# A change to a kernel

A Trainium2 kernel in raw Bass. Each change is traced through the code before it is run; then its result is given, and at the end why.

## The inputs

From the reference program:

~~~python
D_MODEL = 1024
BATCH = 1
SEQ = 256
DEPTH = 1
DEC_BATCH = 8
DEC_SEQ = 1
PAST_LEN = 2048
PAGE_SIZE = 128
GDN_HEADS = 4
GDN_DK = 128
GDN_DV = 128
CONV_WIDTH = 4
GDN_CHUNK = 64
MLA_HEADS = 4
MLA_NOPE = 128
MLA_ROPE = 64
MLA_V = 128
MLA_Q_RANK = 384
MLA_KV_RANK = 256
ROPE_THETA = 10000.0
Q_BLOCK = 128
MLA_SCALE = (MLA_NOPE + MLA_ROPE) ** -0.5
MEM_TOKENS = 256
X_HEADS = 4
X_HEAD_DIM = D_MODEL // X_HEADS
N_EXPERTS = 32
TOP_K = 4
D_FF = D_MODEL
SWIGLU_LIMIT = 7.0
SWIGLU_ALPHA = 1.702
NORM_EPS = 1e-6
GDN_QK_W = GDN_HEADS * GDN_DK
GDN_V_W = GDN_HEADS * GDN_DV
CONV_CH = 2 * GDN_QK_W + GDN_V_W
MLA_OUT_W = MLA_HEADS * MLA_V
MIX_WIDTH = GDN_V_W + MLA_OUT_W
IN_SPLITS = (CONV_CH, GDN_V_W, GDN_HEADS, GDN_HEADS, MLA_Q_RANK, MLA_KV_RANK, MLA_ROPE)
IN_COLS = CONV_CH + GDN_V_W + 2 * GDN_HEADS + MLA_Q_RANK + MLA_KV_RANK + MLA_ROPE
kernel_name = 'hybrid_gdn_mla_xmem_moe_step'
~~~

The reference program's inputs, by name, type and shape:

~~~text
x_prompt: float32 [1, 256, 1024]
x_sample: float32 [8, 1, 1024]
state_gdn: float32 [1, 8, 4, 128, 128]
state_conv: float32 [1, 8, 3, 1536]
cache_latent: float32 [160, 1, 128, 256]
cache_krope: float32 [160, 1, 128, 64]
page_table: int32 [8, 16]
cache_mem_k: float32 [1, 8, 256, 4, 256]
cache_mem_v: float32 [1, 8, 256, 4, 256]
mem_prompt: float32 [1, 256, 1024]
norm_mix: float32 [1, 1024]
w_in: float32 [1, 1024, 2760]
conv_w: float32 [1, 4, 1536]
a_log: float32 [1, 4]
dt_bias: float32 [1, 4]
gdn_norm: float32 [1, 128]
q_norm: float32 [1, 384]
w_uq: float32 [1, 384, 4, 192]
kv_norm: float32 [1, 256]
w_uk: float32 [1, 256, 4, 128]
w_uv: float32 [1, 256, 4, 128]
w_out: float32 [1, 1024, 1024]
norm_x: float32 [1, 1024]
mem_norm: float32 [1, 1024]
w_xq: float32 [1, 1024, 1024]
w_xk: float32 [1, 1024, 1024]
w_xv: float32 [1, 1024, 1024]
w_xo: float32 [1, 1024, 1024]
norm_ffn: float32 [1, 1024]
w_router: float32 [1, 1024, 32]
b_router: float32 [1, 32]
w_e1: float32 [1, 32, 1024, 2048]
b_e1: float32 [1, 32, 2048]
w_e2: float32 [1, 32, 1024, 1024]
b_e2: float32 [1, 32, 1024]
norm_final: float32 [1024]
~~~

## The kernel

This version passes the check below. Parts that the changes do not touch are left out, as marked.

~~~python
import numpy as np
import concourse.bass as bass
from concourse import mybir
F32 = mybir.dt.float32
BF16 = mybir.dt.bfloat16
I32 = mybir.dt.int32
ALU = mybir.AluOpType
ACT = mybir.ActivationFunctionType
AX = mybir.AxisListType.X
P = 128
D = 1024
KD = D // P
SEQ, DEC = 256, 8
TOK = SEQ + DEC
NT = 3
ROWS = (P, P, DEC)
# ... lines 17 to 19 left out
CB = CONV // P
# ... lines 21 to 24 left out
QR, KVR, ROPE, NOPE = 384, 256, 64, 128
QK = NOPE + ROPE
PAST, PAGE = 2048, 128
# ... lines 28 to 30 left out
MEM = 256
NE, TOPK = 32, 4
SLOTS = 64
EPS = 1e-6
NEG = -1e30
LEVELS = 6
C_ID, C_ONE, C_TRI, C_BLK, C_LVL = 0, 128, 256, 384, 512
C_BEF = C_LVL + LEVELS * P
C_CAUS = C_BEF + P
C_IOTA = C_CAUS + P
# ... lines 41 to 48 left out
ARENA = 45680
CACHED = (PAST // P) * (KVR + ROPE)
AT_WIN, AT_HEADS, AT_HIST = 0, 22528, 44032
V_CONV, V_MIX, V_MEM, V_X, V_FFN, V_Q, V_GDN, V_ALL = 0, 48, 56, 64, 72, 80, 83, 84
# ... lines 53 to 69 left out
    half = ROPE // 2
    freq = (1.0 / (np.float32(10000.0) ** (np.arange(half, dtype=np.float32) / np.float32(half)))).astype(np.float32)
    for t in range(NT):
        pos = (t * P + r if t < 2 else np.full(P, PAST)).astype(np.float32)
# ... lines 74 to 79 left out
    sel = np.repeat(np.tile(np.eye(NE, dtype=np.float32), (3, 1)), SLOTS, axis=1)
# ... lines 81 to 83 left out
        self.sem, self.n = sem, 0
    def link(self, eng, ins):
        self.n += 1
        ins.then_inc(self.sem, 1)
        eng.wait_ge(self.sem, self.n)
class Arena:
    def __init__(self, tensor, at):
        self.tensor, self.at = tensor, at
    def take(self, shape, dt=F32):
# ... lines 93 to 102 left out
def rep(ap, shape):
    return ap.unsqueeze(len(ap.shape)).broadcast_to(shape)
def rep1(ap, shape):
    return ap.unsqueeze(1).broadcast_to(shape)
def cols(t):
    return slice(t * P, t * P + ROWS[t])
def build(nc, x_prompt, x_sample, state_gdn, state_conv, cache_latent, cache_krope, page_table,
# ... lines 110 to 115 left out
    def sem(name, lasting=False):
        s = nc.alloc_semaphore(name)
        if not lasting:
            recent.append(s)
        return s
# ... lines 121 to 127 left out
    vec = keep("vec", [P, V_ALL])
    res = keep("res", [P, NT, D])
    xnT = keep("xnT", [P, KD, TOK])
    arena = keep("arena", [P, ARENA])
    small = keep("small", [P, 64])
    ps = nc.alloc_psum_tensor("ps", [P, 8, 512], F32)
    def c_(at, n=P, rows=P):
        return cst[0:rows, at:at + n]
    ident = c_(C_ID)
    dve_chain, act_chain, pool_chain = (Chain(sem(n, True)) for n in ("dve_steps", "act_steps", "pool_steps"))
# ... lines 138 to 142 left out
    const_loaded, x_loaded, vec_loaded = sem("const_loaded"), sem("x_loaded", True), sem("vec_loaded")
# ... lines 144 to 148 left out
    def norm_steps(tag, src, tiles, gain_at, ready, ready_at, at, dst=None, kept=None, banks=range(8)):
        squared, varied, rooted, scaled = (sem(f"{tag}_{n}") for n in ("squared", "varied", "rooted", "scaled"))
        turned, emptied = sem(f"{tag}_turned"), sem(f"{tag}_emptied")
        place_of = Arena(arena, at)
        junk = place_of.take([P, D])
# ... lines 154 to 156 left out
        def squares(act):
            act.wait_ge(ready, ready_at)
            for t in tiles:
                act_chain.link(act, nc.scalar.activation(junk[0:ROWS[t], :], src[0:ROWS[t], t, :], ACT.Square,
                                                        accum_out=small[0:ROWS[t], t:t + 1]))
            nc.scalar.copy(small[:, 3:4], small[:, 3:4]).then_inc(squared, 1)
            act.wait_ge(varied, 1)
            nc.scalar.activation(small[:, 4:4 + n], small[:, 4:4 + n], ACT.Sqrt).then_inc(rooted, 1)
# ... lines 165 to 169 left out
        def scale(dve, i):
            t, place = tiles[i], i % 2 if kept is None else i
            if i >= 2 and kept is None:
                dve.wait_ge(turned, 2 * (i - 1))
            nc.vector.tensor_scalar(xs[0:ROWS[t], place, :], src[0:ROWS[t], t, :], small[0:ROWS[t], 8 + t:9 + t], None, ALU.mult).then_inc(scaled, 1)
# ... lines 175 to 184 left out
        def take_out(dve, i):
            r = ROWS[tiles[i]]
            for j in range(2):
                dve.wait_ge(turned, 2 * i + j + 1)
                nc.vector.tensor_tensor(dst[:, 4 * j:4 * j + 4, cols(tiles[i])],
                                        ps[:, banks[(2 * i + j) % nb], :].rearrange("p (k n) -> p k n", k=4)[:, :, 0:r],
                                        rep(vec[:, gain_at + 4 * j:gain_at + 4 * j + 4], [P, 4, r]), ALU.mult).then_inc(emptied, 1)
        return squares, factors, scale, turn, take_out
    def normed_transposed(tag, src, tiles, *rest_of, **named):
        squares, factors, scale, turn, take_out = norm_steps(tag, src, tiles, *rest_of, **named)
        with nc.Block() as block:
            @block.scalar
            def _(act):
                squares(act)
            @block.vector
            def _(dve):
                factors(dve)
                scale(dve, 0)
                for i in range(len(tiles)):
                    if i + 1 < len(tiles):
                        scale(dve, i + 1)
                    take_out(dve, i)
            @block.tensor
            def _(pe):
                for i in range(len(tiles)):
                    turn(pe, i)
    with nc.Block() as block:
        squares, factors, scale, turn, take_out = norm_steps("mix", res, (0, 1, 2), V_MIX, x_loaded, 32, AT_HEADS, banks=range(6))
# ... lines 213 to 232 left out
        def _(pe):
            pe.wait_ge(const_loaded, 16)
            pe.wait_ge(vec_loaded, 7 * 16)
            pe.transpose(ps[:, 7, 0:V_ALL], vrow[:, :], c_(C_ID, V_ALL, V_ALL)).then_inc(vec_turned, 1)
            for i in range(NT):
                turn(pe, i)
# ... lines 239 to 259 left out
    sig = heads.take([P, CB, TOK])
    yT = xnT
    AT_SLOTS = 2 * CACHED
# ... lines 263 to 265 left out
    S = keepers.take([P, H, P])
# ... lines 267 to 428 left out
        half = ROPE // 2
# ... lines 430 to 440 left out
    for _ in range(2):
# ... lines 442 to 468 left out
        def _(pool):
            pool.wait_ge(ml["idx"], 1)
            for b in range(2):
                load_sequence(pool, b)
# ... lines 473 to 513 left out
                nc.vector.tensor_copy(krT[0:ROPE, cols(t)], ps[0:ROPE, 2 * t + 1, 2 * P:2 * P + r]).then_inc(ml["moved"], 1)
# ... lines 515 to 665 left out
        def _(sp):
            sp.dma_start(alog[:, :], a_log[0].partition_broadcast(P)).then_inc(decay_loaded, 16)
            sp.dma_start(dtb[:, :], dt_bias[0].partition_broadcast(P)).then_inc(decay_loaded, 16)
            sp.wait_ge(g1["rows_made"], 1)
            sp.dma_start(st[:, :, :], state_gdn[0].rearrange("b h k v -> k (b h) v")).then_inc(state_loaded, 16)
        @block.gpsimd
        def _(pool):
            load_sequence(pool, 2)
# ... lines 674 to 948 left out
        def _(pool):
            for k in range(STEP_SCAN):
                sampled_pool(pool, k)
# ... lines 952 to 986 left out
        def _(act):
            for k in range(STEP_SCAN, STEP_HEAD):
                sampled_act(act, k)
        @block.gpsimd
        def _(pool):
            for k in range(STEP_SCAN, STEP_HEAD):
                sampled_pool(pool, k)
# ... lines 994 to 1046 left out
    AT_WK, AT_MEMT, AT_MV, AT_WOUT, AT_WV, AT_WXQ, AT_WXO = 0, 8192, 10240, 12288, 20480, 28672, 36864
    AT_QX, AT_MKT = AT_WOUT + 3 * D, AT_WOUT + 3 * D + KD * TOK
    weight = lambda at: Arena(arena, at).take([P, KD, D])
    wk, wv, wout, wxq, wxo = (weight(at) for at in (AT_WK, AT_WV, AT_WOUT, AT_WXQ, AT_WXO))
    memt = Arena(arena, AT_MEMT).take([P, 2, D])
    mem_loaded, wkv_loaded, wout_loaded, wxq_loaded, wxo_loaded = (
        sem(n, True) for n in ("mem_loaded", "wkv_loaded", "wout_loaded", "wxq_loaded", "wxo_loaded"))
# ... lines 1054 to 1058 left out
        link = lambda ins: dve_chain.link(dve, ins)
# ... lines 1060 to 1069 left out
        place = Arena(arena, AT_SLOTS)
        osq01, sig01 = place.take([P, 2 * H, P]), place.take([P, 2, H * P])
        @block.sync
        def _(sp):
            load_w_out(sp, 0)
            store(sp, gdn_prompt[0, 0].rearrange("h k v -> k h v"), S[:, :, :])
            sp.wait_ge(sm["updated"], H)
            store(sp, gdn_sample[0].rearrange("b h k v -> k (b h) v"), st[:, :, :])
        @block.scalar
        def _(act):
            nc.scalar.activation(sig01, rest[:, 0:2, Z0:Z0 + H * P], ACT.Sigmoid).then_inc(gn["sig"], 1)
            for k in range(STEP_HEAD, STEP_REST):
                sampled_act(act, k)
        @block.gpsimd
        def _(pool):
            for k in range(STEP_HEAD, STEP_REST):
                sampled_pool(pool, k)
# ... lines 1087 to 1147 left out
        place = Arena(arena, AT_HEADS)
        osq, sig = place.take([P, H, P]), place.take([P, 1, H * P])
        o3 = otok[:, :, :, :].rearrange("p t h n -> p (t h) n")
        @block.sync
        def _(sp):
            load_w_out(sp, 1)
            sp.wait_ge(sa["pv_done"], DEC)
            sp.dma_start(memt, mem_prompt[0].rearrange("(t p) d -> p t d", p=P)).then_inc(mem_loaded, 16)
            sp.dma_start(wk, w_xk[0].rearrange("(k p) n -> p k n", p=P)).then_inc(wkv_loaded, 16)
        @block.gpsimd
        def _(pool):
            for k in range(STEP_REST, STEPS):
                sampled_pool(pool, k)
        @block.scalar
        def _(act):
            nc.scalar.activation(sig, rest[:, 2:3, Z0:Z0 + H * P], ACT.Sigmoid).then_inc(gn["sig"], 1)
            act.wait_ge(gn["var"], 1)
            nc.scalar.activation(gw[:, 1, :], gw[:, 1, :], ACT.Sqrt).then_inc(gn["root"], 1)
            for k in range(STEP_REST, STEPS):
                sampled_act(act, k)
# ... lines 1168 to 1182 left out
        def _(pe):
            pe.wait_ge(gn["ready"], 1)
            for t in range(NT):
                for h in range(H):
                    r = ROWS[t]
                    last = pe.transpose(ps[:, t, h * P:h * P + r], otok[0:r, t, h, :], c_(C_ID, r, r))
                last.then_inc(gn["turned"], 1)
            for k in range(STEP_REST, STEPS):
                sampled_pe(pe, k)
    clear_semaphores()
    jn = {n: sem("join_" + n) for n in ("turned", "max", "exp", "coef", "coef_turned", "ready", "summed", "out_ready", "out", "y")}
    place = Arena(arena, AT_HEADS)
    m8 = place.take([DEC, 4, 32])
    l8 = place.take([DEC, 4, 32])
    own, top, tot = (place.take([DEC, H]) for _ in range(3))
    coef8 = place.take([DEC, 4, 32])
    part = place.take([DEC, 4, H])
# ... lines 1200 to 1228 left out
        nc.scalar.activation(part, part, ACT.Exp, scale=MLA_SCALE)
        nc.scalar.activation(own, own, ACT.Exp, scale=MLA_SCALE).then_inc(jn["exp"], 1)
    def join_weights(dve):
        link = lambda ins: dve_chain.link(dve, ins)
# ... lines 1233 to 1259 left out
    def no_more(engine, stage=None):
        pass
    def add_projection(tag, src, w, loaded, at, sync, vector, tensor=no_more, scalar=no_more):
        made = sem(f"{tag}_made")
        with nc.Block() as block:
            @block.sync
            def _(sp):
                sync(sp)
            @block.scalar
            def _(act):
                scalar(act)
# ... lines 1271 to 1310 left out
    squares, factors, scale, turn, take_out = norm_steps("mem", memt, (0, 1), V_MEM, mem_loaded, 16, AT_WXO + KD * MEM, dst=memT, banks=(5, 6))
# ... lines 1312 to 1317 left out
        if stage in (2, 3):
# ... lines 1319 to 1338 left out
    oxT = xnT
    G = 4
# ... lines 1341 to 1344 left out
    squares, factors, scale, turn, take_out = norm_steps("x", res, (0, 1, 2), V_X, x_loaded, 64, AT_WOUT, banks=(6, 7))
# ... lines 1346 to 1380 left out
        def _(act):
            squares(act)
# ... lines 1383 to 1397 left out
    RING = 12
# ... lines 1399 to 1403 left out
    def fill(sp, n, e):
        s, x = n % RING, n % 2
        if n < 16:
            k = n // 2
            src = w_e1[0, bass.ds(e + x, 1), k * P:(k + 1) * P, :].rearrange("a p n -> (a p) n")
            sp.dma_start(ring[s], src).then_inc(full[s], 16)
        else:
            k = 2 * ((n - 16) // 2)
            src = w_e2[0, bass.ds(e + x, 1), k * P:(k + 2) * P, :].rearrange("a (k p) n -> p (a k) n", p=P)
# ... lines 1413 to 1416 left out
    X_SCALE = XD ** -0.5
    cx = {n: sem("cross_" + n) for n in ("q_made", "q_moved", "scored", "max", "exp", "probs", "turned", "pt_ready", "out", "out_moved")}
    with nc.Block() as block:
        @block.sync
        def _(sp):
            sp.dma_start(wxo, w_xo[0].rearrange("(k p) n -> p k n", p=P)).then_inc(wxo_loaded, 16)
            for n in range(2):
                fill(sp, n, 0)
# ... lines 1425 to 1453 left out
        def _(act):
# ... lines 1455 to 1458 left out
            for h in range(H):
                act.wait_ge(cx["max"], h + 1)
                for i in (2 * h, 2 * h + 1):
                    last = nc.scalar.activation(scx[:, i, :], ps[:, 4 + h, (i % 2) * MEM:(i % 2 + 1) * MEM], ACT.Exp,
                                                bias=small[:, 30 + i:31 + i], scale=X_SCALE, accum_out=small[:, 38 + i:39 + i])
                last.then_inc(cx["exp"], 1)
        @block.vector
        def _(dve):
# ... lines 1467 to 1473 left out
            for h in range(H):
# ... lines 1475 to 1477 left out
                total = small[:, 38 + 2 * h:40 + 2 * h]
# ... lines 1479 to 1492 left out
    sx = {n: sem("scross_" + n) for n in ("q_ready", "turned", "moved_act", "moved_dve", "scored", "max", "exp", "probs", "p_turned", "pt_ready",
                                          "out", "o_moved", "o_turned", "o_done")}
    with nc.Block() as block:
        @block.sync
        def _(sp):
            for n in (2, 3):
                fill(sp, n, 0)
            for b in range(G):
                sp.wait_ge(sx["scored"], b + 1)
                sp.dma_start(Kx[:, b], cache_mem_k[0, G + b].rearrange("(s p) h n -> p s (h n)", p=P)).then_inc(kx_loaded[b], 16)
            sp.wait_ge(sx["out"], 1)
            sp.dma_start(Vx, cache_mem_v[0, G:2 * G].rearrange("b (s p) h n -> p b s (h n)", p=P)).then_inc(vx_loaded, 16)
# ... lines 1505 to 1513 stand in the diff
            for g in range(2):
                for b in range(G):
                    n = g * G + b
                    pe.wait_ge(kx_loaded[b], 16 * (g + 1))
# ... lines 1518 to 1563 left out
        def _(dve):
# ... lines 1565 to 1569 left out
            for g in range(2):
# ... lines 1571 to 1581 left out
                nc.vector.tensor_scalar(pS[:, :], pS[:, :], small[:, 48:49], None, ALU.mult).then_inc(sx["probs"], 1)
                dve.wait_ge(sx["p_turned"], g + 1)
                nc.vector.tensor_copy(pST[:, :, :].rearrange("p s n -> p (s n)"), ps[:, 5, 0:2 * P]).then_inc(sx["pt_ready"], 1)
                dve.wait_ge(sx["o_turned"], g + 1)
                for h in range(H):
                    src = ps[:, 2 + h // 2, :].rearrange("p (k b n) -> p k b n", k=4, b=G)[:, 2 * (h % 2):2 * (h % 2) + 2, :, h]
# ... lines 1588 to 1743 stand in the diff
        eng.wait_ge(free[23 % RING], it * 2 + 2)
    def n_rounds(eng):
        return eng.value_load(rounds[0:1, 0:1], min_val=1, max_val=MAXR)
    def last_pair(eng):
        return eng.value_load(rounds[0:1, 1:2], min_val=PAIRS - 1, max_val=MAXR * PAIRS - 1)
# ... lines 1749 to 1754 stand in the diff
                after = sp.snap(((it + 1) % PAIRS) * 2)
                for n in range(RING, FILLS):
                    sp.wait_ge(free[n % RING], it * 2 + 1)
                    fill(sp, n, e)
                for n in range(RING):
                    sp.wait_ge(free[n % RING], it * 2 + 2)
# ... lines 1761 to 1766 left out
        def _(pe):
            def gather(done):
# ... lines 1769 to 1776 left out
            def expert_bias(it, a, banks):
                mine = pick[:, bass.ds(pe.snap((it % PAIRS) * P), P)] if type(it) is not int else pick[:, 0:P]
                for i, bank in enumerate(banks):
                    pe.matmul(ps[:, bank, :], mine, b1[:, a + i * 512:a + (i + 1) * 512], start=True, stop=True)
            def hidden(it, k):
# ... lines 1782 to 1784 left out
                for c in range(4):
                    for x in range(2):
# ... lines 1787 to 1789 left out
                        if c == 3:
                            last.then_inc(free[n % RING], 1)
            def start_hidden(it):
                expert_bias(it, 0, range(4))
                pe.wait_ge(lp["xe_ready"], it + 1)
# ... lines 1795 to 1800 stand in the diff
            def output(it):
                pe.wait_ge(lp["act"], it + 1)
                for k in range(KD):
                    last = pe.transpose(ps[:, 6 + k // 4, (k % 4) * P:(k % 4 + 1) * P], lin[:, k * P:(k + 1) * P], ident)
                last.then_inc(lp["a_turned"], 1)
                pe.wait_ge(lp["gt_ready"], it + 1)
# ... lines 1807 to 1821 left out
            def combine(it):
                pe.wait_ge(lp["y_act"], it + 1)
                pe.wait_ge(lp["y_dve"], it + 1)
                for t in range(2):
                    for c in range(2):
                        pe.matmul(ps[:, COMBINE_BANKS[2 * t + c], :], gT[:, t, :], ye[:, c * 512:(c + 1) * 512],
                                  start=True, stop=True).then_inc(lp["combined"], 1)
                pe.wait_ge(lp["added"], it * ADDS + (ADDS + 1))
                for j in range(4):
# ... lines 1831 to 1840 stand in the diff
                for k in range(2, KD):
                    hidden(it, k)
                after = pe.snap(it + 1)
                pe.wait_ge(lp["added"], it * ADDS + ADDS)
                gather(after)
                pe.wait_ge(lp["xe_ready"], it + 2)
# ... lines 1847 to 1858 left out
        def _(act):
            def pair(it):
                act.wait_ge(lp["gt_turned"], it + 1)
                nc.scalar.copy(gT[:, 0:2, :], ps[:, 4, 0:2 * P].rearrange("p (t n) -> p t n", t=2))
                nc.scalar.copy(gT[:, 2, 0:DEC], ps[:, 4, 2 * P:2 * P + DEC]).then_inc(lp["gt_ready"], 1)
                act.wait_ge(lp["glu"], it + 1)
                nc.scalar.activation(sg[:, :], glu[:, :], ACT.Sigmoid, scale=1.702).then_inc(lp["sig"], 1)
                act.wait_ge(lp["a_turned"], it + 1)
# ... lines 1867 to 1889 stand in the diff
                    last = nc.vector.tensor_tensor(xe[:, 4 * j:4 * j + 4, :], ps[:, 6 + j, :].rearrange("p (k n) -> p k n", k=4),
                                                   rep(vec[:, V_FFN + 4 * j:V_FFN + 4 * j + 4], [P, 4, P]), ALU.mult)
                last.then_inc(lp["xe_ready"], 1)
            def activation(it):
                wait_hidden(dve, it)
                hid = ps[:, 0:4, :].rearrange("p c (n j) -> p c n j", j=2)
                nc.vector.tensor_scalar(glu[:, :].rearrange("p (c n) -> p c n", c=4), hid[:, :, :, 0], 7.0, None, ALU.min).then_inc(lp["glu"], 1)
                nc.vector.tensor_scalar(lin[:, :].rearrange("p (c n) -> p c n", c=4), hid[:, :, :, 1], 7.0, -7.0, ALU.min, ALU.max).then_inc(lp["clipped"], 1)
                dve.wait_ge(lp["clipped"], it + 1)
                nc.vector.scalar_tensor_tensor(lin[:, :], lin[:, :], 1.0, glu[:, :], ALU.add, ALU.mult).then_inc(lp["joined"], 1)
# ... lines 1900 to 1902 left out
            def add_outputs(it):
# ... lines 1904 to 1907 left out
                for t in range(2):
                    for c in range(2):
                        i = 2 * t + c
                        dve.wait_ge(lp["combined"], it * ADDS + (i + 1))
                        a = res[:, t, c * 512:(c + 1) * 512]
# ... lines 1913 to 1922 stand in the diff
                tables(after)
                activation(it)
                expert_input(after)
# ... lines 1926 to 1933 left out
    with nc.Block() as block:
        place = Arena(arena, AT_MOE)
        nf, junk = place.take([P, D]), place.take([P, D])
# ... lines 1937 to 1947 left out
        def _(act):
            for t in range(NT):
                act_chain.link(act, nc.scalar.activation(junk[0:ROWS[t], :], res[0:ROWS[t], t, :], ACT.Square, accum_out=small[0:ROWS[t], t:t + 1]))
            nc.scalar.copy(small[:, 3:4], small[:, 3:4]).then_inc(fn["sq"], 1)
            act.wait_ge(fn["var"], 1)
            nc.scalar.activation(small[:, 4:7], small[:, 4:7], ACT.Sqrt).then_inc(fn["root"], 1)
# ... lines 1954 to 1962 left out
                nc.vector.scalar_tensor_tensor(a, a, small[0:ROWS[t], 8 + t:9 + t], nf[0:ROWS[t], :], ALU.mult, ALU.mult).then_inc(fn["done"], 1)
# ... lines 1964 to 1982 left out
~~~

## The check

Each version is built for the chip and then run in the instruction-level simulator with its race detector on. The run must end, and the outputs must be finite and agree with the reference within bounds. A version can fail by a data race, a semaphore race, a deadlock, NaN or inf, wrong values, a read of memory that it has not written, or a refusal by the build. The simulator fills memory that was never written with NaN and refuses most reads of bytes that still belong to an earlier tile. The race detector takes semaphore waits and drains, with what follows from them, as order. Queue order serves between TensorE's matmuls and transposes, except in the row-tile case below; on another engine it does not order a compute instruction's write after an earlier compute instruction's read, whatever the distance. It also counts as data races, when nothing orders them, two engines on one PSUM bank and 32-partition quadrant, reads included; two matmuls from different row tiles of one tiling mode into one bank and quadrant; and two Pool instructions in which different Q7 cores both read or both write the same 16 partitions, the cores being counted from each operand's start partition. A wait on an engine's compute instruction covers its earlier compute instructions. Most reads of SBUF or PSUM bytes last written under another tensor's name are refused, padding included.

## Change 1, to the kernel above

~~~diff
--- before.py
+++ after.py
@@ -1505,9 +1505,6 @@
             for b in range(G):
                 sp.wait_ge(sx["scored"], G + b + 1)
                 fill(sp, 4 + b, 0)
-            sp.wait_ge(sx["out"], 2)
-            for n in range(8, RING):
-                fill(sp, n, 0)
         @block.tensor
         def _(pe):
             pe.wait_ge(sx["q_ready"], 1)
@@ -1588,156 +1585,63 @@
                     last = nc.vector.tensor_copy(oxT[:, 2 * h:2 * h + 2, SEQ + g * G:SEQ + (g + 1) * G], src)
                 last.then_inc(sx["o_done"], 1)
     early_moe = Arena(arena, AT_WXQ)
+    XPARTS = 3
+    MAXR = -(-TOK // SLOTS)
+    PAIRS = NE // 2
+    QROWS = 32 * (XPARTS - 1) + DEC
     b1 = early_moe.take([3 * NE, 3 * D], BF16)
     pick = early_moe.take([3 * NE, NE * SLOTS], BF16)
     wr = early_moe.take([P, KD, NE])
     br = early_moe.take([P, NE])
-    AT_MOE = early_moe.at
-    bias = early_moe.take([NE, 3 * D])
-    part = early_moe.take([NE, 3 * D], BF16)
+    LG = early_moe.take([P, NT, NE + 8])
+    LR = early_moe.take([P, NT, NE + 8])
+    top = early_moe.take([P, NT, 8])
+    sel = early_moe.take([P, NT, NE])
+    gate = early_moe.take([P, NT, NE])
+    slot = early_moe.take([P, NT, MAXR * NE + 2])
+    cnt = early_moe.take([P, 16])
+    stat = early_moe.take([P, 16])
+    rounds = early_moe.take([P, 2], I32)
+    resq = early_moe.take([P, D // 4])
+    AT_XP = early_moe.at
+    xp = early_moe.take([P, 2, XPARTS, D], BF16)
+    left_s = early_moe.take([DEC, D])
     assert early_moe.at <= AT_WXO
-    mo = {n: sem("moe_" + n, n.endswith("loaded")) for n in ("r_loaded", "b_loaded", "pick_loaded", "logits", "top", "exp", "sel", "pos", "rounds")}
-    def load_router(sp):
-        sp.dma_start(bias[:, 0:2 * D], b_e1[0]).then_inc(mo["b_loaded"], 16)
-        sp.dma_start(bias[:, 2 * D:3 * D], b_e2[0]).then_inc(mo["b_loaded"], 16)
-        sp.dma_start(wr, w_router[0].rearrange("(k p) n -> p k n", p=P)).then_inc(mo["r_loaded"], 16)
-        sp.dma_start(br, b_router[0].partition_broadcast(P)).then_inc(mo["r_loaded"], 16)
-        sp.dma_start(pick, const_bf16).then_inc(mo["pick_loaded"], 16)
-    def split_biases(dve, stage):
-        if stage > 0:
-            return
-        dve.wait_ge(mo["b_loaded"], 32)
-        for i in range(3):
-            dve_chain.link(dve, nc.vector.tensor_copy(b1[i * NE:(i + 1) * NE, :], bias[:, :]))
-            if i < 2:
-                dve_chain.link(dve, nc.vector.tensor_copy(part[:, :], bias[:, :]))
-                dve_chain.link(dve, nc.vector.tensor_tensor(bias[:, :], bias[:, :], part[:, :], ALU.subtract))
-    add_projection("cross_out", oxT, wxo, wxo_loaded, 16, load_router, split_biases)
-    late_moe = Arena(arena, AT_MOE)
-    XPARTS = 3
-    xp = late_moe.take([P, 2, XPARTS, D], BF16)
-    xq = late_moe.take([P, D], BF16)
-    LG = late_moe.take([P, NT, NE + 8])
-    LR = late_moe.take([P, NT, NE + 8])
-    top = late_moe.take([P, NT, 8])
-    sel = late_moe.take([P, NT, NE])
-    gate = late_moe.take([P, NT, NE])
-    MAXR = -(-TOK // SLOTS)
-    slot = late_moe.take([P, NT, MAXR * NE + 2])
-    cnt = late_moe.take([P, 8])
-    rounds = late_moe.take([P, 2], I32)
-    PAIRS = NE // 2
-    picked = late_moe.take([P, NT, P], BF16)
-    gated = late_moe.take([P, NT, P])
-    gT = late_moe.take([P, NT, P])
-    resq = late_moe.take([P, D // 4])
-    AT_XH = late_moe.at
-    xh = Arena(arena, AT_XH).take([P, NT, D])
+    bias = Arena(arena, AT_XP).take([3 * NE, 3 * D])
+    late_xp = Arena(arena, AT_XP + XPARTS * D // 2)
+    junk = late_xp.take([P, D])
+    middle = late_xp.take([DEC, D], BF16)
+    assert late_xp.at <= AT_XP + XPARTS * D
+    after_mkT = Arena(arena, AT_MKT + KD * MEM)
+    picked = after_mkT.take([P, NT, P], BF16)
+    gated = after_mkT.take([P, NT, P])
+    gT = after_mkT.take([P, NT, P])
+    assert after_mkT.at <= AT_WV
+    xq = Arena(arena, AT_WXO + KD * D).take([P, D], BF16)
+    after_ring = Arena(arena, AT_WOUT + 2048)
+    xT = after_ring.take([P, KD, TOK])
+    left_0 = after_ring.take([P, D])
+    assert after_ring.at <= AT_MKT
+    late_moe = Arena(arena, AT_WXO)
+    AT_MOE = AT_WXO
+    left_1 = late_moe.take([P, D])
     glu = late_moe.take([P, D])
     lin = late_moe.take([P, D])
     sg = late_moe.take([P, D])
-    AT_LEFT = late_moe.at
-    left = Arena(arena, AT_LEFT).take([P, NT, D])
     aT = late_moe.take([P, KD, P])
     ye = late_moe.take([P, D])
     xe = late_moe.take([P, KD, P])
-    middle = Arena(arena, late_moe.at).take([DEC, D], BF16)
-    normed_transposed("ffn", res, (0, 1, 2), V_FFN, x_loaded, 64, late_moe.at, kept=xh)
-    xs_ = {n: sem("xsplit_" + n) for n in ("cleared", "part", "left")}
+    left = (left_0, left_1, left_s)
+    ORDER = (0, 2, 1)
+    mo = {n: sem("moe_" + n, n.endswith("loaded")) for n in (
+        "r_loaded", "b_loaded", "pick_loaded", "bias_cast", "bias_left", "bias_ready", "router_ready", "cleared", "xq_cleared", "made", "joined", "squared", "first_half",
+        "rooted", "scaled", "turned", "moved", "part", "left", "parts_ready", "logits", "top", "sel", "exp", "exps", "pos", "total", "rounds")}
     def x_part(t, i):
         return xp[:, t, i, :] if t < 2 else xq[32 * i:32 * i + DEC, :]
-    with nc.Block() as block:
-        @block.tensor
-        def _(pe):
-            pe.wait_ge(mo["r_loaded"], 32)
-            for t in range(NT):
-                for k in range(KD):
-                    last = pe.matmul(ps[0:ROWS[t], t, 0:NE], xnT[:, k, cols(t)], wr[:, k, :], start=(k == 0), stop=(k == KD - 1))
-            last.then_inc(mo["logits"], 1)
-            pe.wait_ge(mo["sel"], 1)
-            for t in range(NT):
-                r = ROWS[t]
-                for j in range(t):
-                    pe.matmul(ps[0:r, 4 + t, 0:NE], c_(C_ONE, r), sel[:, j, :], start=(j == 0), stop=False)
-                pe.matmul(ps[0:r, 4 + t, 0:NE], c_(C_BEF, r, r), sel[0:r, t, :], start=(t == 0), stop=True)
-            for t in range(NT):
-                last = pe.matmul(ps[:, 7, 0:NE], c_(C_ONE), sel[:, t, :], start=(t == 0), stop=(t == NT - 1))
-            last.then_inc(mo["pos"], 1)
-        @block.gpsimd
-        def _(pool):
-            nc.gpsimd.memset(xq, 0.0).then_inc(xs_["cleared"], 1)
-            for i in range(XPARTS - 1):
-                for t in range(NT):
-                    r = ROWS[t]
-                    pool.wait_ge(xs_["part"], NT * i + t + 1)
-                    src = xh if i == 0 else left
-                    nc.gpsimd.tensor_tensor(left[0:r, t, :], src[0:r, t, :], (middle if t == 2 and i == 1 else x_part(t, i)), ALU.subtract).then_inc(xs_["left"], 1)
-        @block.scalar
-        def _(act):
-            act.wait_ge(xs_["cleared"], 1)
-            for i in range(XPARTS):
-                for t in range(NT):
-                    r = ROWS[t]
-                    if i > 0:
-                        act.wait_ge(xs_["left"], NT * (i - 1) + t + 1)
-                    if t == 2 and i == 1:
-                        nc.scalar.copy(middle, left[0:r, t, :])
-                    nc.scalar.copy(x_part(t, i), (xh if i == 0 else left)[0:r, t, :]).then_inc(xs_["part"], 1)
-            act.wait_ge(mo["top"], NT)
-            for t in range(NT):
-                r = ROWS[t]
-                last = nc.scalar.activation(gate[0:r, t, :], LG[0:r, t, 0:NE], ACT.Exp, bias=cnt[0:r, t:t + 1])
-            last.then_inc(mo["exp"], 1)
-        @block.vector
-        def _(dve):
-            link = lambda ins: dve_chain.link(dve, ins)
-            nc.vector.memset(LG[:, :, NE:NE + 8], 3 * NEG)
-            nc.vector.memset(sel[:, :, :], 0.0)
-            nc.vector.memset(slot, -1.0)
-            nc.vector.memset(resq, 0.0)
-            nc.vector.memset(gT[:, 2, :], 0.0)
-            link(nc.vector.memset(gate[:, :, :], 0.0))
-            dve.wait_ge(mo["logits"], 1)
-            for t in range(NT):
-                r = ROWS[t]
-                link(nc.vector.tensor_tensor(LG[0:r, t, 0:NE], ps[0:r, t, 0:NE], br[0:r, :], ALU.add))
-                link(nc.vector.max(top[0:r, t, :], LG[0:r, t, :]))
-                nc.vector.tensor_scalar(cnt[0:r, t:t + 1], top[0:r, t, 0:1], -1.0, None, ALU.mult).then_inc(mo["top"], 1)
-                link(nc.vector.memset(top[0:r, t, TOPK:8], 3 * NEG))
-                link(nc.vector.match_replace(LR[0:r, t, :], top[0:r, t, :], LG[0:r, t, :], 4 * NEG))
-                link(nc.vector.tensor_tensor(sel[0:r, t, :], LR[0:r, t, 0:NE], LG[0:r, t, 0:NE], ALU.not_equal))
-            nc.vector.tensor_copy(small[:, 61:62], small[:, 62:63]).then_inc(mo["sel"], 1)
-            dve.wait_ge(mo["exp"], 1)
-            link(nc.vector.tensor_tensor(gate[:, :, :], gate[:, :, :], sel[:, :, :], ALU.mult))
-            link(nc.vector.tensor_reduce(cnt[:, 3:6], gate[:, :, :], AX, ALU.add))
-            link(nc.vector.tensor_scalar(cnt[:, 3:6], cnt[:, 3:6], 1e-30, None, ALU.max))
-            link(nc.vector.reciprocal(cnt[:, 3:6], cnt[:, 3:6]))
-            nc.vector.tensor_tensor(gate[:, :, :], gate[:, :, :], rep(cnt[:, 3:6], [P, NT, NE]), ALU.mult)
-            dve.wait_ge(mo["pos"], 1)
-            for t in range(NT):
-                r = ROWS[t]
-                first = slot[0:r, t, 0:NE]
-                link(nc.vector.scalar_tensor_tensor(first, ps[0:r, 4 + t, 0:NE], 1.0, sel[0:r, t, :], ALU.add, ALU.mult))
-                link(nc.vector.tensor_scalar(first, first, -1.0, None, ALU.add))
-                for i in range(1, MAXR):
-                    last = nc.vector.tensor_scalar(slot[0:r, t, i * NE:(i + 1) * NE], first, -float(SLOTS * i), None, ALU.add)
-            link(last)
-            for i in range(1, XPARTS):
-                nc.vector.tensor_copy(slot[32 * i:32 * i + DEC, 2, :], slot[0:DEC, 2, :])
-            for j in range(4):
-                nc.vector.tensor_copy(resq[32 * j:32 * j + DEC, :], res[0:DEC, 2, j * D // 4:(j + 1) * D // 4])
-            link(nc.vector.tensor_reduce(cnt[:, 6:7], ps[:, 7, 0:NE], AX, ALU.max))
-            link(nc.vector.memset(cnt[:, 7:8], 1.0))
-            for i in range(1, MAXR):
-                link(nc.vector.scalar_tensor_tensor(cnt[:, 7:8], cnt[:, 6:7], float(SLOTS * i), cnt[:, 7:8], ALU.is_gt, ALU.add))
-            link(nc.vector.tensor_scalar(cnt[:, 6:7], cnt[:, 7:8], float(NE // 2), -1.0, ALU.mult, ALU.add))
-            nc.vector.tensor_copy(rounds[:, 0:1], cnt[:, 7:8])
-            nc.vector.tensor_copy(rounds[:, 1:2], cnt[:, 6:7]).then_inc(mo["rounds"], 1)
-    lp = {n: sem("pair_" + n) for n in ("picked", "gathered", "xe_ready", "gt_turned", "gt_ready", "glu", "clipped", "joined", "sig", "act", "a_turned",
+    lp = {n: sem("pair_" + n) for n in ("picked", "gated", "gathered", "xe_ready", "gt_turned", "gt_ready", "glu", "clipped", "joined", "sig", "act", "a_turned",
                                         "a_act", "a_dve", "y_act", "y_dve", "combined", "added")}
     COMBINE_BANKS = (6, 7, 4, 5)
     ADDS = len(COMBINE_BANKS) + 1
-    QROWS = 32 * (XPARTS - 1) + DEC
     def wait_hidden(eng, it):
         eng.wait_ge(free[15 % RING], it * 2 + 2)
     def wait_y(eng, it):
@@ -1749,6 +1653,15 @@
     with nc.Block() as block:
         @block.sync
         def _(sp):
+            sp.dma_start(wr, w_router[0].rearrange("(k p) n -> p k n", p=P)).then_inc(mo["r_loaded"], 16)
+            sp.dma_start(br, b_router[0].partition_broadcast(P)).then_inc(mo["r_loaded"], 16)
+            for i in range(3):
+                sp.dma_start(bias[i * NE:(i + 1) * NE, 0:2 * D], b_e1[0]).then_inc(mo["b_loaded"], 16)
+                sp.dma_start(bias[i * NE:(i + 1) * NE, 2 * D:3 * D], b_e2[0]).then_inc(mo["b_loaded"], 16)
+            sp.dma_start(pick, const_bf16).then_inc(mo["pick_loaded"], 16)
+            for n in range(8, RING):
+                fill(sp, n, 0)
+            sp.wait_ge(mo["rounds"], 1)
             nr = n_rounds(sp)
             with sp.Fori(0, nr * PAIRS - 1) as it:
                 e = sp.snap((it % PAIRS) * 2)
@@ -1795,6 +1708,7 @@
                 hidden(it, 0)
             def turn_gates(it):
                 pe.wait_ge(lp["added"], it * ADDS + 3)
+                pe.wait_ge(lp["gated"], it + 1)
                 for t in range(NT):
                     last = pe.transpose(ps[:, 4, t * P:t * P + ROWS[t]], gated[0:ROWS[t], t, :], c_(C_ID, ROWS[t], ROWS[t]))
                 last.then_inc(lp["gt_turned"], 1)
@@ -1831,10 +1745,73 @@
                     last = pe.matmul(ps[32 * j:32 * j + 32, 6, 0:D // 4], gT[:, 2, 0:32], ye[:, j * D // 4:(j + 1) * D // 4],
                                      start=True, stop=True, tile_position=(0, 32 * j))
                 last.then_inc(lp["combined"], 1)
+            def project(t, n, steps):
+                for k in steps:
+                    last = pe.matmul(ps[:, 2 * t + n, :], oxT[:, k, cols(t)], wxo[:, k, n * 512:(n + 1) * 512], start=(k == 0), stop=(k == KD - 1))
+                if KD - 1 in steps:
+                    last.then_inc(mo["made"], 1)
+            def turn(t, half):
+                for k in range(4):
+                    last = pe.transpose(ps[:, 5 + half, k * P:(k + 1) * P], res[:, t, (4 * half + k) * P:(4 * half + k + 1) * P], ident)
+                last.then_inc(mo["turned"], 1)
+            def logits(t, bank, steps):
+                for k in steps:
+                    last = pe.matmul(ps[0:ROWS[t], bank, 0:NE], xT[:, k, cols(t)], wr[:, k, :], start=(k == 0), stop=(k == KD - 1))
+                if KD - 1 in steps:
+                    last.then_inc(mo["logits"], 1)
+            def positions(t, bank, before):
+                r = ROWS[t]
+                for i, j in enumerate(before):
+                    pe.matmul(ps[0:r, bank, 64:64 + NE], c_(C_ONE, r), sel[:, j, :], start=(i == 0), stop=False)
+                pe.matmul(ps[0:r, bank, 64:64 + NE], c_(C_BEF, r, r), sel[0:r, t, :], start=not before, stop=True).then_inc(mo["pos"], 1)
+            pe.wait_ge(wxo_loaded, 16)
+            for n in range(2):
+                project(0, n, range(KD))
+            for k in range(KD):
+                for j in range(4):
+                    last = pe.matmul(ps[32 * j:32 * j + DEC, 4, 0:D // 4], oxT[:, k, cols(2)], wxo[:, k, j * D // 4:(j + 1) * D // 4],
+                                     start=(k == 0), stop=(k == KD - 1), tile_position=(0, 32 * j))
+            last.then_inc(mo["made"], 1)
+            pe.wait_ge(mo["joined"], 2)
+            for half in range(2):
+                turn(0, half)
+            pe.wait_ge(mo["joined"], 3)
+            for k in range(KD):
+                last = pe.transpose(ps[:, 7, k * DEC:(k + 1) * DEC], res[0:DEC, 2, k * P:(k + 1) * P], c_(C_ID, DEC, DEC))
+            last.then_inc(mo["turned"], 1)
+            project(1, 0, range(0, 4))
+            pe.wait_ge(mo["router_ready"], 1)
+            pe.wait_ge(mo["moved"], 2)
+            logits(0, 0, range(KD))
+            pe.wait_ge(mo["moved"], 3)
+            logits(2, 1, range(KD))
+            project(1, 0, range(4, KD))
+            project(1, 1, range(0, 5))
+            pe.wait_ge(mo["joined"], 4)
+            turn(1, 0)
+            pe.wait_ge(mo["sel"], 1)
+            positions(0, 0, ())
+            pe.wait_ge(mo["sel"], 2)
+            positions(2, 1, (0,))
+            project(1, 1, range(5, KD))
+            pe.wait_ge(mo["moved"], 4)
+            logits(1, 7, range(0, 4))
+            pe.wait_ge(mo["joined"], 5)
+            turn(1, 1)
+            pe.wait_ge(mo["moved"], 5)
+            logits(1, 7, range(4, KD))
+            pe.wait_ge(mo["sel"], 3)
+            positions(1, 2, (0, 2))
+            for t in range(NT):
+                last = pe.matmul(ps[:, 3, 0:NE], c_(C_ONE), sel[:, t, :], start=(t == 0), stop=(t == NT - 1))
+            last.then_inc(mo["total"], 1)
+            pe.wait_ge(mo["parts_ready"], NT)
+            gather(0)
             pe.wait_ge(mo["pick_loaded"], 16)
+            pe.wait_ge(mo["bias_ready"], 1)
+            pe.wait_ge(mo["rounds"], 1)
+            start_hidden(0)
             nr = n_rounds(pe)
-            gather(0)
-            start_hidden(0)
             with pe.Fori(0, nr * PAIRS - 1) as it:
                 hidden(it, 1)
                 turn_gates(it)
@@ -1867,23 +1844,212 @@
                 nc.scalar.copy(aT[:, 0:4, :].rearrange("p k n -> p (k n)"), ps[:, 6, :]).then_inc(lp["a_act"], 1)
                 wait_y(act, it)
                 nc.scalar.copy(ye[:, 0:512], ps[:, 4, :]).then_inc(lp["y_act"], 1)
+            def squares(t, half=None):
+                a, b = (0, D) if half is None else (512 * half, 512 * (half + 1))
+                at = 3 if half == 0 else t
+                return nc.scalar.activation(junk[0:ROWS[t], a:b], res[0:ROWS[t], t, a:b], ACT.Square, accum_out=stat[0:ROWS[t], at:at + 1])
+            def root(t):
+                bias_at = 5 if t == 1 else 4
+                nc.scalar.activation(stat[0:ROWS[t], 6 + t:7 + t], stat[0:ROWS[t], t:t + 1], ACT.Sqrt, scale=1.0 / D,
+                                     bias=stat[0:ROWS[t], bias_at:bias_at + 1]).then_inc(mo["rooted"], 1)
+            def cast_part(t, i, a=0, b=D):
+                return nc.scalar.copy(x_part(t, i)[:, a:b], left[t][:, a:b])
+            act.wait_ge(mo["cleared"], 1)
+            act_chain.link(act, nc.scalar.activation(stat[:, 12:13], stat[:, 4:5], ACT.Sqrt))
+            act.wait_ge(mo["b_loaded"], 6 * 16)
+            nc.scalar.copy(b1[:, :], bias[:, :]).then_inc(mo["bias_cast"], 1)
+            act.wait_ge(mo["bias_left"], 1)
+            nc.scalar.copy(b1[NE:2 * NE, :], bias[NE:2 * NE, :])
+            nc.scalar.copy(b1[2 * NE:3 * NE, :], bias[2 * NE:3 * NE, :]).then_inc(mo["bias_cast"], 1)
+            act.wait_ge(mo["bias_left"], 2)
+            nc.scalar.copy(b1[2 * NE:3 * NE, :], bias[2 * NE:3 * NE, :]).then_inc(mo["bias_ready"], 1)
+            act.wait_ge(mo["joined"], 2)
+            act_chain.link(act, squares(0))
+            root(0)
+            act.wait_ge(mo["joined"], 3)
+            act_chain.link(act, squares(2))
+            root(2)
+            act.wait_ge(mo["scaled"], 1)
+            cast_part(0, 0).then_inc(mo["part"], 1)
+            act.wait_ge(mo["scaled"], 2)
+            act.wait_ge(mo["xq_cleared"], 1)
+            cast_part(2, 0).then_inc(mo["part"], 1)
+            act.wait_ge(mo["left"], 1)
+            cast_part(0, 1).then_inc(mo["part"], 1)
+            act.wait_ge(mo["left"], 2)
+            cast_part(2, 1)
+            nc.scalar.copy(middle, left_s).then_inc(mo["part"], 1)
+            act.wait_ge(mo["left"], 3)
+            cast_part(0, 2).then_inc(mo["parts_ready"], 1)
+            act.wait_ge(mo["left"], 4)
+            cast_part(2, 2).then_inc(mo["parts_ready"], 1)
+            act.wait_ge(mo["joined"], 4)
+            squares(1, 0).then_inc(mo["first_half"], 1)
+            act.wait_ge(mo["joined"], 5)
+            act_chain.link(act, squares(1, 1))
+            act.wait_ge(mo["squared"], 1)
+            root(1)
+            for half in range(2):
+                act.wait_ge(mo["scaled"], 3 + half)
+                cast_part(1, 0, 512 * half, 512 * (half + 1)).then_inc(mo["part"], 1)
+            for half in range(2):
+                act.wait_ge(mo["left"], 5 + half)
+                cast_part(1, 1, 512 * half, 512 * (half + 1)).then_inc(mo["part"], 1)
+            for half in range(2):
+                act.wait_ge(mo["left"], 7 + half)
+                last = cast_part(1, 2, 512 * half, 512 * (half + 1))
+            last.then_inc(mo["parts_ready"], 1)
+            act.wait_ge(mo["top"], NT)
+            for t in range(NT):
+                r = ROWS[t]
+                last = nc.scalar.activation(gate[0:r, t, :], LG[0:r, t, 0:NE], ACT.Exp, bias=cnt[0:r, t:t + 1])
+            last.then_inc(mo["exp"], 1)
+            act.wait_ge(mo["rounds"], 1)
             nr = n_rounds(act)
             with act.Fori(0, nr * PAIRS) as it:
                 pair(it)
+        @block.gpsimd
+        def _(pool):
+            def take_off(t, part, a=0, b=D):
+                nc.gpsimd.tensor_tensor(left[t][:, a:b], left[t][:, a:b], part[:, a:b], ALU.subtract).then_inc(mo["left"], 1)
+            nc.gpsimd.memset(xq, 0.0).then_inc(mo["xq_cleared"], 1)
+            pool.wait_ge(mo["bias_cast"], 1)
+            nc.gpsimd.tensor_tensor(bias[:, :], bias[:, :], b1[:, :], ALU.subtract).then_inc(mo["bias_left"], 1)
+            pool.wait_ge(mo["bias_cast"], 2)
+            nc.gpsimd.tensor_tensor(bias[2 * NE:3 * NE, :], bias[2 * NE:3 * NE, :], b1[2 * NE:3 * NE, :], ALU.subtract).then_inc(mo["bias_left"], 1)
+            pool.wait_ge(mo["part"], 1)
+            take_off(0, x_part(0, 0))
+            pool.wait_ge(mo["part"], 2)
+            take_off(2, x_part(2, 0))
+            pool.wait_ge(mo["part"], 3)
+            take_off(0, x_part(0, 1))
+            pool.wait_ge(mo["part"], 4)
+            take_off(2, middle)
+            for i in range(2):
+                for half in range(2):
+                    pool.wait_ge(mo["part"], 5 + 2 * i + half)
+                    take_off(1, x_part(1, i), 512 * half, 512 * (half + 1))
         @block.vector
         def _(dve):
+            link = lambda ins: dve_chain.link(dve, ins)
+            def join(t, n):
+                r = res[:, t, n * 512:(n + 1) * 512]
+                nc.vector.tensor_tensor(r, r, ps[:, 2 * t + n, :], ALU.add).then_inc(mo["joined"], 1)
+            def take_out(t, half):
+                nc.vector.tensor_copy(xT[:, 4 * half:4 * half + 4, cols(t)], ps[:, 5 + half, :].rearrange("p (k n) -> p k n", k=4)).then_inc(mo["moved"], 1)
+            def scale(t, a=0, b=D):
+                nc.vector.tensor_scalar(left[t][:, a:b], res[0:ROWS[t], t, a:b], stat[0:ROWS[t], 9 + t:10 + t], None, ALU.mult).then_inc(mo["scaled"], 1)
+            def factor(t):
+                link(nc.vector.reciprocal(stat[0:ROWS[t], 9 + t:10 + t], stat[0:ROWS[t], 6 + t:7 + t]))
+            def choose(t, bank):
+                r = ROWS[t]
+                link(nc.vector.scalar_tensor_tensor(LG[0:r, t, 0:NE], ps[0:r, bank, 0:NE], stat[0:r, 9 + t:10 + t], br[0:r, :], ALU.mult, ALU.add))
+                link(nc.vector.max(top[0:r, t, :], LG[0:r, t, :]))
+                nc.vector.tensor_scalar(cnt[0:r, t:t + 1], top[0:r, t, 0:1], -1.0, None, ALU.mult).then_inc(mo["top"], 1)
+                link(nc.vector.memset(top[0:r, t, TOPK:8], 3 * NEG))
+                link(nc.vector.match_replace(LR[0:r, t, :], top[0:r, t, :], LG[0:r, t, :], 4 * NEG))
+                nc.vector.tensor_tensor(sel[0:r, t, :], LR[0:r, t, 0:NE], LG[0:r, t, 0:NE], ALU.not_equal).then_inc(mo["sel"], 1)
+            def place_in(t, bank):
+                r = ROWS[t]
+                first = slot[0:r, t, 0:NE]
+                link(nc.vector.scalar_tensor_tensor(first, ps[0:r, bank, 64:64 + NE], 1.0, sel[0:r, t, :], ALU.add, ALU.mult))
+                link(nc.vector.tensor_scalar(first, first, -1.0, None, ALU.add))
+                for i in range(1, MAXR):
+                    last = nc.vector.tensor_scalar(slot[0:r, t, i * NE:(i + 1) * NE], first, -float(SLOTS * i), None, ALU.add)
+                return last
+            def first_picks(t):
+                for x in range(2):
+                    q = ROWS[t] if t < 2 else QROWS
+                    last = nc.vector.tensor_scalar(picked[0:q, t, 64 * x:64 * x + 64], c_(C_IOTA, SLOTS, q), slot[0:q, t, x:x + 1], None, ALU.is_equal)
+                return last
+            def first_gates():
+                for x in range(2):
+                    for t in range(NT):
+                        q = ROWS[t] if t < 2 else QROWS
+                        last = nc.vector.tensor_scalar(gated[0:q, t, 64 * x:64 * x + 64], c_(C_IOTA, SLOTS, q), slot[0:q, t, x:x + 1],
+                                                       gate[0:q, t, x:x + 1], ALU.is_equal, ALU.mult)
+                last.then_inc(lp["gated"], 1)
+            nc.vector.memset(stat[:, 4:5], EPS).then_inc(mo["cleared"], 1)
+            nc.vector.memset(LG[:, :, NE:NE + 8], 3 * NEG)
+            nc.vector.memset(sel[:, :, :], 0.0)
+            nc.vector.memset(slot, -1.0)
+            nc.vector.memset(resq, 0.0)
+            nc.vector.memset(gT[:, 2, :], 0.0)
+            link(nc.vector.memset(gate[:, :, :], 0.0))
+            dve.wait_ge(mo["r_loaded"], 32)
+            nc.vector.tensor_tensor(wr, wr, rep(vec[:, V_FFN:V_FFN + KD], [P, KD, NE]), ALU.mult).then_inc(mo["router_ready"], 1)
+            for n in range(2):
+                dve.wait_ge(mo["made"], n + 1)
+                join(0, n)
+            dve.wait_ge(mo["made"], 3)
+            for j in range(4):
+                r = res[0:DEC, 2, j * D // 4:(j + 1) * D // 4]
+                last = nc.vector.tensor_tensor(r, r, ps[32 * j:32 * j + DEC, 4, 0:D // 4], ALU.add)
+            last.then_inc(mo["joined"], 1)
+            dve.wait_ge(mo["rooted"], 1)
+            factor(0)
+            scale(0)
+            for half in range(2):
+                dve.wait_ge(mo["turned"], half + 1)
+                take_out(0, half)
+            dve.wait_ge(mo["turned"], 3)
+            nc.vector.tensor_copy(xT[:, :, cols(2)], ps[:, 7, 0:KD * DEC].rearrange("p (k n) -> p k n", k=KD)).then_inc(mo["moved"], 1)
+            dve.wait_ge(mo["rooted"], 2)
+            factor(2)
+            scale(2)
+            for j in range(4):
+                nc.vector.tensor_copy(resq[32 * j:32 * j + DEC, :], res[0:DEC, 2, j * D // 4:(j + 1) * D // 4])
+            dve.wait_ge(mo["logits"], 1)
+            choose(0, 0)
+            dve.wait_ge(mo["made"], 4)
+            join(1, 0)
+            dve.wait_ge(mo["logits"], 2)
+            choose(2, 1)
+            dve.wait_ge(mo["first_half"], 1)
+            nc.vector.tensor_scalar(stat[:, 5:6], stat[:, 3:4], 1.0 / D, EPS, ALU.mult, ALU.add).then_inc(mo["squared"], 1)
+            dve.wait_ge(mo["turned"], 4)
+            take_out(1, 0)
+            dve.wait_ge(mo["pos"], 1)
+            link(place_in(0, 0))
+            first_picks(0)
+            dve.wait_ge(mo["pos"], 2)
+            link(place_in(2, 1))
+            for i in range(1, XPARTS):
+                last = nc.vector.tensor_copy(slot[32 * i:32 * i + DEC, 2, :], slot[0:DEC, 2, :])
+            link(last)
+            first_picks(2)
+            dve.wait_ge(mo["made"], 5)
+            join(1, 1)
+            dve.wait_ge(mo["turned"], 5)
+            take_out(1, 1)
+            dve.wait_ge(mo["rooted"], 3)
+            factor(1)
+            for half in range(2):
+                scale(1, 512 * half, 512 * (half + 1))
+            dve.wait_ge(mo["logits"], 3)
+            choose(1, 7)
+            dve.wait_ge(mo["pos"], 3)
+            link(place_in(1, 2))
+            first_picks(1).then_inc(lp["picked"], 1)
+            dve.wait_ge(mo["total"], 1)
+            link(nc.vector.tensor_reduce(cnt[:, 6:7], ps[:, 3, 0:NE], AX, ALU.max))
+            link(nc.vector.memset(cnt[:, 7:8], 1.0))
+            for i in range(1, MAXR):
+                link(nc.vector.scalar_tensor_tensor(cnt[:, 7:8], cnt[:, 6:7], float(SLOTS * i), cnt[:, 7:8], ALU.is_gt, ALU.add))
+            link(nc.vector.tensor_scalar(cnt[:, 6:7], cnt[:, 7:8], float(NE // 2), -1.0, ALU.mult, ALU.add))
+            nc.vector.tensor_copy(rounds[:, 0:1], cnt[:, 7:8])
+            nc.vector.tensor_copy(rounds[:, 1:2], cnt[:, 6:7]).then_inc(mo["rounds"], 1)
             def tables(done):
                 for x in range(2):
                     for t in range(NT):
                         q = ROWS[t] if t < 2 else QROWS
                         io = c_(C_IOTA, SLOTS, q)
-                        if type(done) is int:
-                            place, mine = slice(x, x + 1), slice(x, x + 1)
-                        else:
-                            place, mine = bass.ds(done * 2 + x, 1), bass.ds((done % PAIRS) * 2 + x, 1)
-                        nc.vector.tensor_scalar(picked[0:q, t, 64 * x:64 * x + 64], io, slot[0:q, t, place], None, ALU.is_equal)
+                        place, mine = bass.ds(done * 2 + x, 1), bass.ds((done % PAIRS) * 2 + x, 1)
+                        last = nc.vector.tensor_scalar(picked[0:q, t, 64 * x:64 * x + 64], io, slot[0:q, t, place], None, ALU.is_equal)
+                        if x == 1 and t == NT - 1:
+                            last.then_inc(lp["picked"], 1)
                         last = nc.vector.tensor_scalar(gated[0:q, t, 64 * x:64 * x + 64], io, slot[0:q, t, place], gate[0:q, t, mine], ALU.is_equal, ALU.mult)
-                last.then_inc(lp["picked"], 1)
+                last.then_inc(lp["gated"], 1)
             def expert_input(done):
                 dve.wait_ge(lp["gathered"], done + 1)
                 for j in range(2):
@@ -1913,10 +2079,17 @@
                         nc.vector.tensor_tensor(a, a, ps[:, COMBINE_BANKS[i], :], ALU.add).then_inc(lp["added"], 1)
                 dve.wait_ge(lp["combined"], it * ADDS + ADDS)
                 nc.vector.tensor_tensor(resq, resq, ps[:, 6, 0:D // 4], ALU.add).then_inc(lp["added"], 1)
+            dve.sem_inc(lp["added"], ADDS)
+            dve.wait_ge(mo["exp"], 1)
+            link(nc.vector.tensor_tensor(gate[:, :, :], gate[:, :, :], sel[:, :, :], ALU.mult))
+            link(nc.vector.tensor_reduce(cnt[:, 3:6], gate[:, :, :], AX, ALU.add))
+            link(nc.vector.tensor_scalar(cnt[:, 3:6], cnt[:, 3:6], 1e-30, None, ALU.max))
+            link(nc.vector.reciprocal(cnt[:, 3:6], cnt[:, 3:6]))
+            link(nc.vector.tensor_tensor(gate[:, :, :], gate[:, :, :], rep(cnt[:, 3:6], [P, NT, NE]), ALU.mult))
+            expert_input(0)
+            first_gates()
+            dve.wait_ge(mo["rounds"], 1)
             nr = n_rounds(dve)
-            dve.sem_inc(lp["added"], ADDS)
-            tables(0)
-            expert_input(0)
             with dve.Fori(0, nr * PAIRS - 1) as it:
                 after = dve.snap(it + 1)
                 dve.wait_ge(lp["gt_turned"], it + 1)
~~~

### Trace

**Step 1. Inventory of the hunks.**
- Cross block, sync: the `sx["out"]` ≥ 2 wait and fills 8 to 11 leave.
- Arena hunk: the `cross_out` projection, `split_biases` and norm blocks leave. The overlays now include `bias` over `xp`, `junk`/`middle` over `xp[:, 1]`, `left_0`/`xT` below `AT_MKT`, `picked`/`gated`/`gT` below `AT_WV`, and `left_1` through `xe` over `wxo`. New `mo` semaphores and `lp["gated"]` appear.
- Sync hunk: router, bias and pick loads, fills 8 to 11, and a wait on `rounds`.
- PE hunks: `turn_gates` waits on `gated`. Projection, transposes, logits and positions are interleaved over banks 0 to 7.
- ACT hunk: bias casts, squares, roots, part casts, exp.
- Pool hunk: `xq` memset, bias and part subtractions.
- DVE hunks: joins, moves, choice, slots, first picks and gates, and a changed `tables`.

**Step 2. Space.** Counting 4-byte words from 28672: `b1` 1536, `pick` 1024, `wr` 256, `br` 32, `LG` and `LR` 240, `top` 24, `sel` and `gate` 192, `slot` 3·162 = 486, `cnt` and `stat` 32, `rounds` 2, `resq` 256. The sum is 4080, so `AT_XP` = 32752. `xp` takes 3072 and `left_s` 1024, ending at 36848, under 36864. `xT` and `left_0` run 14336 + 2112 + 1024 = 17472 = `AT_MKT`. `picked`, `gated`, `gT` run 19520 + 192 + 384 + 384 = 20480 = `AT_WV`. `xq` ends at 45568, under 45680. Any rounding in `Arena.take` is left out; these sums fit without it.

**Step 3. Overlays inside `xp`.** `bias` covers words 32752 to 35824 on partitions 0 to 95. `junk` starts at `AT_XP + XPARTS * D // 2` = 34288 and ends at 35312, which is `bias` columns 1536 to 2560. `middle` covers 35312 to 35824. So each ACT write to `junk` has to follow every read of `bias`.

**Step 4. Bias rounds.** ACT waits `b_loaded` 96, which is six DMAs of 16, so the full sum means all landed. Trip one: ACT reads all of `bias` and raises `bias_cast` to 1; Pool subtracts and raises `bias_left` to 1; ACT waits for that. Trip two: ACT reads rows 32 to 95, `bias_cast` 2, Pool rewrites rows 64 to 95, `bias_left` 2, ACT waits. These earlier ACT reads are therefore covered through Pool. Trip three is `nc.scalar.copy(b1[2 * NE:3 * NE, :], bias[2 * NE:3 * NE, :]).then_inc(mo["bias_ready"], 1)`. It reads `bias` on partitions 64 to 95, all 3072 columns.

**Step 5. What stands between that read and the first `junk` write?** The next ACT lines are `act.wait_ge(mo["joined"], 2)` and `act_chain.link(act, squares(0))`. `squares(0)` writes `junk[0:128, 0:1024]`, covering words 34288 to 35312 on partitions 64 to 95. The link's wait comes after its own instruction, so it orders later ones only. Could `joined` 2 carry the order? It is raised by DVE's `join(0, 1)`. Before that DVE waits `r_loaded` and `made` 1 and 2. PE's `project(0, n)` waits only `wxo_loaded`. No one on that path waits for `bias_ready`; its sole waiter is PE, just before `start_hidden(0)`. The pair is a read then a write on ACT with only the queue between them. The check says that queue order there does not order a write after an earlier read. This is an unordered access to the same SBUF bytes.

**Step 6. Does the same overlap bite elsewhere?** `cast_part(0, 0)` writes `xp[:, 0, 0]` over `bias` columns 0 to 512, but the ACT chain wait after `squares(0)` covers the earlier copy. `middle` is written later still. `cast_part(1, 0)` overwrites `junk` after `act_chain.link(act, squares(1, 1))`. `cast_part(1, 2)` overwrites `middle` after `left` 7, beyond Pool's read at `left` 4. Only `squares(0)` is exposed.

**Step 7. PSUM.** `project(0)` uses banks 0 and 1, and the sample rows use bank 4. `logits(0, 0)` follows `moved` 2, which DVE raises after both joins. `logits(2, 1)` follows `moved` 3. `turn(1, 0)` rewrites bank 5 after the same waits. `positions(0, 0)` follows `sel` 1, and `positions(2, 1)` follows `sel` 2. `positions(1, 2)` and the total in bank 3 come after `joined` 5. `logits(1, 7)` is split, yet `turn(1, 1)` between its halves goes to bank 6, so its zero region is untouched. `start_hidden` waits on `rounds` before rewriting banks 0 to 3. No collision shows here.

**Step 8. Progress.** DVE needs `rooted` 1 before `take_out(0, 0)`. ACT reaches `root(0)` once the Pool bias exchange ends, and Pool needs only ACT. For `made` 4, PE runs `project(1, 0)` to its end after `moved` 3, which DVE supplied. `first_half` needs `joined` 4 and `left` 4, and both have earlier producers. `squared` 1 follows, then `root(1)`, then `factor(1)`. `sel` 3 precedes `pos` 3, and `exp` follows `top` 3. No cycle is visible in the printed lines.

**Step 9. Values and the remaining writers.** `wr` is scaled by the gain and logits by the reciprocal root in `choose`, consistent with normalising later. For tile 1, `stat[3]`/D + EPS is the bias for the second half's square sum. `left_1` overwrites `wxo` after `made` 5, PE's last read. `xq` is cleared before `cast_part(2, 0)`. The Pool subtractions use matching cores for operands and output. `gated` rises once before the loop and once per `tables`, meeting `it + 1`. The `ring` placement is left out, so fills 8 to 11 against old readers rest on the block boundary.

**Step 10. Weighing.** The values and space look sound, and most of the schedule is carefully guarded. The exception is the last ACT read of `bias` followed by ACT's `junk` write, which has no completion wait on any schedule. The detector should meet it at the first `squares(0)`. The forecast is a data race. The residual doubt lies in the unseen `Arena` lines that fix the overlay.

Verdict before the run: it fails with a data race (chance of passing: 14 in 100).

### Result

The version failed with a data race.

~~~text
RaceCondition: Single-core race (core 0)
WRITE(arena) without proper synchronization with prior op READ(arena) which is Activation instruction #205, but this WRITE is only synchronized with Activation instructions through #204.
Prior Instruction I-5660 : ACT TensorCopy wait:S[moe_bias_left]>=2 out=[dt.bfloat16@arena_set+5904384:[[91360, 32], [1, 3072]]] in=[dt.float32@arena_set+2956272:[[45680, 32], [1, 3072]]]  update:S[moe_bias_ready]++1
Current Instruction I-5662 : ACT Activation wait:S[moe_joined]>=2 out=[dt.float32@arena_set+34288:[[45680, 128], [1, 1024]], dt.float32@arena_set+32478:[[45680, 128], [1, 1]]] in=[dt.float32@res_set:[[3072, 128], [1, 1024]], 0, 1, 0] func=ActivationFunctionType.Square  update:S[act_steps]++1
~~~

## Trying a fix

Step 5 found this fault: I-5660 is the third bias copy, ACT instruction #205, and I-5662 is `squares(0)` writing `junk` at word 34288. The `moe_joined` wait covers ACT only through #204. The repair can supply a completion wait between them; `bias_ready` already marks that copy.

~~~diff
--- before.py
+++ after.py
@@ -1864,4 +1864,5 @@
             act.wait_ge(mo["bias_left"], 2)
             nc.scalar.copy(b1[2 * NE:3 * NE, :], bias[2 * NE:3 * NE, :]).then_inc(mo["bias_ready"], 1)
+            act.wait_ge(mo["bias_ready"], 1)
             act.wait_ge(mo["joined"], 2)
             act_chain.link(act, squares(0))
~~~

`bias_ready` rises once, when the copy completes, so ACT's new wait orders every earlier read of `bias` before `junk`, `middle` and the `xp` parts. PE's wait for the same count still holds, no total or address moves, and the copy needs nothing after itself, so no deadlock arises. Later `junk` writes already follow chain waits or `first_half`. The remaining risk is a second fault hidden behind this one, likeliest in the left-out `ring` placement or `gather`. Chance of passing: 77 in 100.

The patched version passed the check.

The run confirms that the one wait removes the reported race and that nothing else fails, though the patched version was not run on a chip. It cures the fault, giving up only the overlap of the last bias copy with `squares(0)`. "The `moe_joined` wait covers ACT only through #204" is false: `bias_left` 2 gives that cover. I-5660 is the fourth ACT copy from `bias`, not the third: the second trip of the exchange has two copies, and this one is the third trip. ACT also never waits for `first_half`; the later `junk` writes follow chain waits, and `squares(1, 1)` writes other columns than `squares(1, 0)`. The left-out `ring` and `gather` risks were guesses.

## Why change 1 failed

The rule is the check's: on this engine queue order does not order a write after an earlier read. Before the change DVE split the biases under `dve_chain` links, in a block ahead of the one that squared, so no ACT copy read `bias`. Whether a chip would be harmed is unclear: the same-engine hazard measured in the Trainium skill's "VectorE: DVE Perf Modes" is read-after-write.

The trace in hindsight. The forecast of the trace was right, by the reported cause. Steps 3 and 5 decided it and hold: the overlay, and the absence of any `bias_ready` wait on the path through `joined`. The message's 34288 confirms the layout that step 10 left in doubt because `Arena` is left out. Step 6's claim that only `squares(0)` is exposed rests on the chain wait after it; the pass cannot test this for the later writes over `bias`, because the new wait stands before them too. The pass does bear out, for the simulator, the conclusions of steps 7 to 9 on PSUM, progress and values, and fills 8 to 11, whose `ring` placement step 9 could not see. The trace named no second fault, and the run showed none.

To carry over. When scratch is newly overlaid on a staging buffer, look for a completion wait or a drain, direct or through another engine, between the last read of the shared bytes and the first write of the scratch over them, even when both run on the same engine; a chain link after the write orders only what follows it.
